# A change to a kernel

A Trainium2 kernel in Tile. Each change is traced through the code before it is run; then its result is given, and at the end why.

## The inputs

From the reference program:

~~~python
D_MODEL = 2048
BATCH = 1
SEQ = 256
DEPTH = 1
POOL_WINDOWS = (2, 4, 8, 16)
POOL_GROUPS = 4
POOL_WIDTH = D_MODEL // 2
POOL_GROUP_DIM = POOL_WIDTH // POOL_GROUPS
GLA_HEADS = 4
GLA_KEY_DIM = D_MODEL // 2
GLA_VALUE_DIM = D_MODEL
GLA_HEAD_K = GLA_KEY_DIM // GLA_HEADS
GLA_HEAD_V = GLA_VALUE_DIM // GLA_HEADS
GLA_GATE_RANK = 16
GLA_GATE_TAU = 16.0
GLA_CHUNK = 64
D_FF = -(-8 * D_MODEL // (3 * 256)) * 256
N_BRANCHES = 2
EPS = 1e-6
IN_SIZES = (POOL_WIDTH, GLA_KEY_DIM, GLA_KEY_DIM, GLA_VALUE_DIM, GLA_GATE_RANK, GLA_VALUE_DIM, N_BRANCHES * D_MODEL)
D_IN = sum(IN_SIZES)
kernel_name = "hybrid_pool_gla_gated_block"
_drawn_inputs = setup_inputs
def setup_inputs(seed: int = 0) -> dict:
    key = jax.random.key(seed)
    ks = jax.random.split(key, 20)
    f32 = jnp.float32
    L = DEPTH
    def nrm(k, shape, fan_in):
        return jax.random.normal(k, shape, f32) * (fan_in ** -0.5)
    def gain(k, shape):
        return 1.0 + 0.05 * jax.random.normal(k, shape, f32)
    return {
        "x": jax.random.normal(ks[0], (BATCH, SEQ, D_MODEL), f32),
        "norm_mix_pre": gain(ks[1], (L, D_MODEL)),
        "w_in": nrm(ks[2], (L, D_MODEL, D_IN), D_MODEL),
        "w_gate_up": nrm(ks[3], (L, GLA_GATE_RANK, GLA_KEY_DIM), GLA_GATE_RANK),
        "b_gate": 0.1 * jax.random.normal(ks[4], (L, GLA_KEY_DIM), f32),
        "w_pool": nrm(ks[5], (L, POOL_GROUPS, POOL_GROUP_DIM, POOL_GROUP_DIM), POOL_GROUP_DIM),
        "pool_scale": gain(ks[6], (L, POOL_WIDTH)),
        "gla_norm": gain(ks[7], (L, GLA_HEAD_V)),
        "w_branch_a": nrm(ks[8], (L, POOL_WIDTH, D_MODEL), POOL_WIDTH),
        "w_branch_b": nrm(ks[9], (L, GLA_VALUE_DIM, D_MODEL), GLA_VALUE_DIM),
        "b_branch_gates": 0.01 * jax.random.normal(ks[10], (L, N_BRANCHES, D_MODEL), f32),
        "w_out": nrm(ks[11], (L, D_MODEL, D_MODEL), D_MODEL),
        "norm_mix_post": gain(ks[12], (L, D_MODEL)),
        "norm_ffn_pre": gain(ks[13], (L, D_MODEL)),
        "w_ffn_gate": nrm(ks[14], (L, D_MODEL, D_FF), D_MODEL),
        "w_ffn_up": nrm(ks[15], (L, D_MODEL, D_FF), D_MODEL),
        "w_ffn_down": nrm(ks[16], (L, D_FF, D_MODEL), D_FF),
        "norm_ffn_post": gain(ks[17], (L, D_MODEL)),
    }
def setup_inputs(seed=0):
    import zlib
    import numpy as np
    out = dict(_drawn_inputs(seed))
    spreads = {}
    factors = {'b_gate': 2.943, 'b_branch_gates': 8.0}
    for name, (base, spread) in spreads.items():
        noise = np.random.default_rng([zlib.crc32(name.encode()), seed]).standard_normal(out[name].shape)
        drawn = base * np.exp(spread * noise) if base else spread * noise
        out[name] = __import__('jax').numpy.asarray(drawn.astype(out[name].dtype))
    for name, factor in factors.items():
        out[name] = (out[name] * factor).astype(out[name].dtype)
    return out
~~~

## The kernel

This version passes the check below. Lines that stand in the diff are not repeated here, as marked.

~~~python
from collections import deque
from contextlib import ExitStack
import concourse.bass as bass
import concourse.tile as tile
from concourse import mybir
from concourse._compat import with_exitstack
F32 = mybir.dt.float32
F32R = mybir.dt.float32r
I32 = mybir.dt.int32
AF = mybir.ActivationFunctionType
ALU = mybir.AluOpType
P = 128
T = 256
NT = T // P
D = 2048
DFF = 5632
HEADS = 4
DK = 256
DV = 512
RANK = 16
WINDOWS = (2, 4, 8, 16)
EPS = 1e-6
# ... lines 23 to 29 stand in the diff
def tile_hybrid_block(ctx: ExitStack, tc: tile.TileContext, *aps):
    (x, norm_mix_pre, w_in, w_gate_up, b_gate, w_pool, pool_scale, gla_norm, w_branch_a,
     w_branch_b, b_branch_gates, w_out, norm_mix_post, norm_ffn_pre, w_ffn_gate, w_ffn_up,
     w_ffn_down, norm_ffn_post, c_ident, c_mask, c_count, out) = aps
# ... lines 34 to 40 stand in the diff
    trp = ctx.enter_context(tc.tile_pool(name="trp", bufs=4, space=bass.MemoryType.PSUM))
    uid = [0]
    def nm(s):
        uid[0] += 1
        return f"{s}_{uid[0]}"
    def scratch():
        return scr.tile([P, CW], F32, tag="scr", name=nm("scr"))
    def bank():
        return trp.tile([P, CW], F32, tag="tr", name=nm("tr"))
    def f32(ap):
        return ap.bitcast(F32)
    xa = [one.tile([P, D], F32, tag=f"X{t}", name=f"x{t}") for t in range(NT)]
    ident = one.tile([P, P], F32, tag="ident", name="ident")
    masks = one.tile([P, 64 * len(LEVELS) + P], I32, tag="masks", name="masks")
# ... lines 55 to 66 stand in the diff
                    ("ps", pool_scale[0]), ("gn", gla_norm[0])):
        n = v.shape[0] // P
        act.dma_start(rows[at:at + n, :], v.rearrange("(k p) -> k p", p=P))
        col[name] = at
# ... lines 71 to 78 stand in the diff
        pe.transpose(dst, src, ident[:src.shape[0], :src.shape[0]])
    def rstd_of(ss, n, width, tag):
        m = st.tile([P, width], F32, tag="ms", name=nm("ms"))
        dve.tensor_scalar(m, ss, 1.0 / n, EPS, op0=ALU.mult, op1=ALU.add)
        r = one.tile([P, width], F32, tag=tag, name=nm(tag))
        pool.tensor_tensor(r, m, mhalf[:, :width], op=ALU.pow)
        return r
    class Act:
        def __init__(self, name, groups, tag):
            self.hi = [one.tile([P, 4, T], F32R, tag=f"{tag}{g}h", name=f"{name}{g}h") for g in range(groups)]
            self.lo = [one.tile([P, 4, T], F32R, tag=f"{tag}{g}l", name=f"{name}{g}l") for g in range(groups)]
        def split(self, g, sl, src, scale=None):
            hi, lo = self.hi[g][sl], self.lo[g][sl]
            if scale is None:
                act.activation(hi, src, AF.Copy)
                dve.tensor_tensor(lo, src, f32(hi), op=ALU.subtract)
# ... lines 95 to 107 stand in the diff
    def prepare(n):
        j, g = steps[n]
        r0 = (j.k0 + g * GK) * P
        raw = wp.tile([P, GK, CW + RANK], F32, tag="raw", name=nm("raw"))
        hi = wp.tile([P, GK, CW + RANK], F32R, tag="wh", name=nm("wh"))
        lo = wp.tile([P, GK, CW + RANK], F32R, tag="wl", name=nm("wl"))
        s = (slice(None), slice(None), slice(0, j.width))
        sync.dma_start(raw[s], j.w[r0:r0 + GK * P, j.c0:j.c0 + j.width].rearrange("(g p) c -> p g c", p=P))
# ... lines 116 to 134 stand in the diff
    ps0 = bank()
    transpose(ps0[:, :52], rows)
    dve.tensor_copy(cols, ps0[:, :52])
    hT = Act("h", 4, "A")
    def transpose_in(src, dst, kpair, name):
        ps = bank()
        v = ps.rearrange("p (k c) -> p k c", k=2)
        for i in range(2):
            k = kpair * 2 + i
            for t in range(NT):
                transpose(v[:, i, t * P:(t + 1) * P], src[t][:, k * P:(k + 1) * P])
# ... lines 146 to 195 stand in the diff
            dve.tensor_copy(dst[:, :, :sh], src[:, :, :sh])
            dve.tensor_tensor(dst[:, :, sh:], src[:, :, sh:], src[:, :, :T - sh], op=ALU.add)
            src, i, sh = dst, 1 - i, sh * 2
        d = bufs[i]
        dve.tensor_tensor(src[:, :, :w - 1], src[:, :, :w - 1],
                          counts[:, None, :w - 1].to_broadcast([P, 2, w - 1]), op=ALU.mult)
# ... lines 202 to 211 stand in the diff
        for i in range(2):
# ... lines 213 to 250 stand in the diff
        act.activation(s, s, AF.Exp, scale=-1.0)
        act.activation(s, s, AF.Ln, bias=1.0)
# ... lines 253 to 268 stand in the diff
                for h in LEVELS + (P,):
                    for p in range(2):
                        bg.append(lambda h=h, p=p: gla_level(h, p))
        return done
# ... lines 273 to 282 stand in the diff
        v = ps.rearrange("p (a c) -> p a c", a=4)
        for a in range(2):
            for t in range(NT):
                for k in range(2):
                    pe.matmul(v[:, a * 2 + t, :], kT[:, a * 2 + k, t * P:(t + 1) * P],
                              qT[:, a * 2 + k, t * P:(t + 1) * P], start=k == 0, stop=k == 1)
        eye = masks[:, 64 * len(LEVELS):]
        dve.copy_predicated(ad, eye[:, None, :].to_broadcast([P, 4, P]), v)
    def gla_level(h, p):
        qT, kT, kb, qb, ad = (gl[x, p] for x in ("q", "k", "kb", "qb", "ad"))
        pp, ss = gl["P"][p], gl["S"][p]
        def halves(a):
            r = a.rearrange("p k (b two h) -> p (k b) two h", two=2, h=h)
            return r[:, :, 0, :], r[:, :, 1, :]
        q_up = halves(qT)[1]
        k_lo = halves(kT)[0]
        b_lo = halves(kb)[0]
        p_lo, p_up = halves(pp)
        s_lo, s_up = halves(ss)
        qv = qb.rearrange("p k (b h) -> p (k b) h", h=h)
        act.activation(qv, p_up, AF.Exp, scale=1.0 / TAU)
        dve.tensor_tensor(qv, qv, q_up, op=ALU.mult)
        if h > 1:
            act.activation(b_lo, s_lo, AF.Exp, scale=1.0 / TAU)
            dve.tensor_tensor(b_lo, b_lo, k_lo, op=ALU.mult)
        if h < P:
            nb = 4 * T // (2 * h)
            dve.tensor_tensor(s_lo, s_lo, p_up[:, :, h - 1:h].to_broadcast([P, nb, h]), op=ALU.add)
            dve.tensor_tensor(p_up, p_up, p_lo[:, :, h - 1:h].to_broadcast([P, nb, h]), op=ALU.add)
        ps = bank()
        if h < P:
            for a in range(2):
                for t in range(NT):
                    for k in range(2):
                        c = (a * 2 + t) * 64
                        pe.matmul(ps[:, c:c + 64], kb[:, a * 2 + k, t * P:(t + 1) * P],
                                  qb[:, a * 2 + k, t * 64:(t + 1) * 64], start=k == 0, stop=k == 1)
            m = masks[:, LEVELS.index(h) * 64:(LEVELS.index(h) + 1) * 64]
            b = 64 // h
            mv = m.rearrange("p (b h) -> p b h", h=h)[:, None].to_broadcast([P, 4, b, h])
            av = ad.rearrange("p a (b two h) -> p a b two h", two=2, h=h)[:, :, :, 1, :]
            dve.copy_predicated(av, mv, ps[:, :256].rearrange("p (a b h) -> p a b h", a=4, h=h))
        else:
            for a in range(2):
# ... lines 327 to 352 stand in the diff
        r = st.tile([P, 1], F32, tag="rso", name=nm("rso"))
# ... lines 354 to 363 stand in the diff
            for k in range(2):
                for t in range(NT):
# ... lines 366 to 376 stand in the diff
                act.activation(ya[t][:, n * CW:(n + 1) * CW], j.ps[t], AF.Copy)
        return done
    def broadcast(v):
        b = st.tile([P, CW], F32, tag="bc", name=nm("bc"), bufs=3)
# ... lines 381 to 387 stand in the diff
                if which == 0:
                    g = scratch()
                else:
                    if gb[t] is None:
                        gb[t] = one.tile([P, D], F32, tag=f"X{t}", name=f"gb{t}")
                    g = gb[t][:, c]
                dve.scalar_tensor_tensor(g, j.ps[t], rz(t), bc, op0=ALU.mult, op1=ALU.add)
                act.activation(g, g, AF.Sigmoid)
                if which == 0:
                    dve.tensor_tensor(ya[t][:, c], ya[t][:, c], g, op=ALU.mult)
# ... lines 398 to 404 stand in the diff
            for t in range(NT):
                dve.tensor_tensor(gb[t][:, c], gb[t][:, c], j.ps[t], op=ALU.mult)
                dve.tensor_tensor(ya[t][:, c], ya[t][:, c], gb[t][:, c], op=ALU.add)
            to_operand(mix["m"], n, [ya[t][:, c] for t in range(NT)])
        return done
    def to_operand(dst, g, nat):
        for i in range(2):
            ps = bank()
            v = ps.rearrange("p (k c) -> p k c", k=2)
            for k in range(2):
                for t in range(NT):
                    transpose(v[:, k, t * P:(t + 1) * P], nat[t][:, (i * 2 + k) * P:(i * 2 + k + 1) * P])
            dst.split(g, (slice(None), slice(i * 2, i * 2 + 2), slice(None)), v)
# ... lines 418 to 561 stand in the diff
_OUTS = [((1, T, D), "float32")]
def _constants():
    import numpy as np
    j = np.arange(P)[:, None]
    i = np.arange(64)[None, :]
    m = [(j // h == 2 * (i // h)) for h in LEVELS] + [np.eye(P, dtype=bool)]
    ident = np.eye(P, dtype=np.float32)
    counts = np.tile((np.float32(1.0) / np.arange(1, 17, dtype=np.float32))[None, :], (P, 1))
    return {"ident": ident, "mask": np.concatenate(m, axis=1).astype(np.int32), "count": counts}
def kernel(**inputs):
    import numpy as _np
    import concourse.bacc as _bacc
    import concourse.tile as _tile
    from concourse import mybir as _mybir
    from concourse.bass_utils import run_bass_kernel_spmd as _run
    nc = _bacc.Bacc("TRN2", target_bir_lowering=False, num_devices=1)
    arrays, args = {}, []
    for name, a in [(n, _np.ascontiguousarray(inputs[n])) for n in _INS] + list(_constants().items()):
        arrays[f"in_{name}_dram"] = a
        args.append(nc.dram_tensor(f"in_{name}_dram", a.shape, _mybir.dt.from_np(a.dtype), kind="ExternalInput").ap())
    for i, (shape, dtype) in enumerate(_OUTS):
        dt = _mybir.dt.from_np(_np.dtype(dtype))
        args.append(nc.dram_tensor(f"out_{i}_dram", shape, dt, kind="ExternalOutput").ap())
    with _tile.TileContext(nc) as tc:
        tile_hybrid_block(tc, *args)
    r = _run(nc, [arrays], core_ids=[0])
    got = tuple(r.results[0][f"out_{i}_dram"] for i in range(len(_OUTS)))
    return got[0]
~~~

## The check

Each version is built for the chip and then run in the instruction-level simulator with its race detector on. The run must end, and the outputs must be finite and agree with the reference within bounds. A version can fail by a data race, a semaphore race, a deadlock, NaN or inf, wrong values, a read of memory that it has not written, or a refusal by the build. The simulator fills memory that was never written with NaN and refuses most reads of bytes that still belong to an earlier tile. Tile gives a tile its slot at its first write; tiles of one tag take their slots in the order in which the code first writes them, while other ready work may be reordered; a deadlock over slots is found when the kernel is built.

## Change 1, to the kernel above

~~~diff
--- before.py
+++ after.py
@@ -23,7 +23,9 @@
 TAU = 16.0
 CW = 512
 GK = 2
+BUFS = 4
 OFF_P, OFF_Q, OFF_K, OFF_V, OFF_G, OFF_R, OFF_GA = 0, 1024, 2048, 3072, 5120, 5136, 7184
+WARM = 9
 LEVELS = (1, 2, 4, 8, 16, 32, 64)
 C_ID, C_MASK, C_EYE, C_CNT = 0, 512, 512 + 64 * len(LEVELS), 0
 @with_exitstack
@@ -34,7 +36,7 @@
     nc = tc.nc
     act, dve, pool, pe, sync = nc.scalar, nc.vector, nc.gpsimd, nc.tensor, nc.sync
     one = ctx.enter_context(tc.tile_pool(name="one", bufs=1))
-    wp = ctx.enter_context(tc.tile_pool(name="wp", bufs=4))
+    wp = ctx.enter_context(tc.tile_pool(name="wp", bufs=BUFS))
     scr = ctx.enter_context(tc.tile_pool(name="scr", bufs=5))
     st = ctx.enter_context(tc.tile_pool(name="st", bufs=4))
     acc = ctx.enter_context(tc.tile_pool(name="acc", bufs=4, space=bass.MemoryType.PSUM))
@@ -55,12 +57,8 @@
     counts = one.tile([P, 16], F32, tag="counts", name="counts")
     rows = one.tile([52, P], F32, tag="rows", name="rows")
     cols = one.tile([P, 52], F32, tag="cols", name="cols")
-    wgu = one.tile([RANK, 1024], F32, tag="wgu", name="wgu")
     mhalf = one.tile([P, 4], F32, tag="mhalf", name="mhalf")
     sync.dma_start(ident, c_ident)
-    for t in range(NT):
-        for h in range(2):
-            sync.dma_start(xa[t][:, h * 1024:(h + 1) * 1024], x[0, t * P:(t + 1) * P, h * 1024:(h + 1) * 1024])
     at = 0
     col = {}
     for name, v in (("pre", norm_mix_pre[0]), ("ffn", norm_ffn_pre[0]), ("bg", b_gate[0]),
@@ -71,8 +69,12 @@
         at += n
     act.dma_start(masks, c_mask)
     act.dma_start(counts, c_count)
-    act.dma_start(wgu, w_gate_up[0])
     pool.memset(mhalf, -0.5)
+    warm = scratch()
+    dve.memset(warm, 0.0)
+    wps = bank()
+    for _ in range(WARM):
+        pe.matmul(wps[:, :P], warm[:, :P], warm[:, :P], start=True, stop=True)
     def column(name, k):
         return cols[:, col[name] + k:col[name] + k + 1]
     def transpose(dst, src):
@@ -95,13 +97,17 @@
             else:
                 act.activation(hi, src, AF.Copy, scale=scale)
                 dve.scalar_tensor_tensor(lo, src, scale, f32(hi), op0=ALU.mult, op1=ALU.subtract)
-        def get(self, k, t):
-            s = (slice(None), k % 4, slice(t * P, (t + 1) * P))
+        def get(self, k, t=None):
+            s = (slice(None), k % 4, slice(0, T) if t is None else slice(t * P, (t + 1) * P))
             return self.hi[k // 4][s], self.lo[k // 4][s]
     class Job:
-        def __init__(self, w, lhs, kt, c0, width, done, k0=0):
+        def __init__(self, w, lhs, kt, c0, done, width=CW, k0=0, across=False, head=0, tail=0):
             self.w, self.lhs, self.kt, self.c0, self.width, self.done, self.k0 = w, lhs, kt, c0, width, done, k0
-            self.ps = None
+            self.across, self.groups, self.ps, self.extra = across, kt // GK, None, None
+            both = tuple(range(NT))
+            self.units = [(g, (t,)) for t in both for g in range(head)]
+            self.units += [(g, both) for g in range(head, self.groups - tail)]
+            self.units += [(g, (t,)) for t in both for g in range(self.groups - tail, self.groups)]
     jobs = []
     bg = deque()
     ready = {}
@@ -116,19 +122,30 @@
         act.activation(hi[s], raw[s], AF.Copy)
         dve.tensor_tensor(lo[s], raw[s], f32(hi[s]), op=ALU.subtract)
         ready[n] = (hi, lo)
-    def multiply(n):
+    def multiply(n, ts):
         j, g = steps[n]
-        hi, lo = ready.pop(n)
+        hi, lo = ready[n]
         if j.ps is None:
             j.ps = [acc.tile([P, CW], F32, tag="acc", name=nm("acc")) for _ in range(NT)]
             j.extra = [bank() for _ in range(NT)] if j.width > CW else None
         for i in range(GK):
             k = g * GK + i
             first, last = k == 0, k == j.kt - 1
-            for t in range(NT):
-                ah, al = j.lhs.get(k, t)
-                for part, (c, e) in enumerate([(j.width - CW, j.width)] + ([(0, j.width - CW)] if j.extra else [])):
-                    dst = j.extra[t][:, :e - c] if part else j.ps[t]
+            if j.across:
+                ah, al = j.lhs().get(k)
+                for c in range(4):
+                    dst = j.ps[c // 2][:, c % 2 * T:(c % 2 + 1) * T]
+                    wh, wl = hi[:, i, c * P:(c + 1) * P], lo[:, i, c * P:(c + 1) * P]
+                    pe.matmul(dst, wh, ah, start=first and c % 2 == 0, stop=False)
+                    pe.matmul(dst, wl, ah, start=False, stop=False)
+                    pe.matmul(dst, wh, al, start=False, stop=last and c % 2 == 1)
+                continue
+            for t in ts:
+                ah, al = j.lhs().get(k, t)
+                parts = [(j.ps[t], j.width - CW, j.width)]
+                if j.extra:
+                    parts.append((j.extra[t][:, :j.width - CW], 0, j.width - CW))
+                for dst, c, e in parts:
                     pe.matmul(dst, ah, hi[:, i, c:e], start=first, stop=False)
                     pe.matmul(dst, ah, lo[:, i, c:e], start=False, stop=False)
                     pe.matmul(dst, al, hi[:, i, c:e], start=False, stop=last)
@@ -146,50 +163,47 @@
         for i in range(2):
             k = kpair * 2 + i
             dst.split(k // 4, (slice(None), k % 4, slice(None)), v[:, i, :], scale=column(name, k))
-    ss0 = one.tile([P, NT], F32, tag="ss0", name="ss0")
     rs = {}
+    part0 = one.tile([P, NT, 4], F32, tag="part0", name="part0")
+    def squares(src, part, ts, cs):
+        for t in ts:
+            for c in cs:
+                act.activation(scratch(), src[t][:, c * CW:(c + 1) * CW], AF.Square, accum_out=part[:, t, c:c + 1])
+    def total(part, ts, tag):
+        w = len(ts)
+        ss = st.tile([P, w], F32, tag="ss", name=nm("ss"))
+        dve.tensor_reduce(ss, part[:, ts[0]:ts[0] + w, :], axis=mybir.AxisListType.X, op=ALU.add)
+        return rstd_of(ss, D, w, tag)
+    def along(r, tag):
+        ps = bank()
+        for t in range(NT):
+            transpose(ps[:, t * P:(t + 1) * P], r[t].to_broadcast([P, P]))
+        rb = one.tile([P, T], F32, tag=tag, name=nm(tag))
+        act.activation(rb, ps[:, :T], AF.Copy)
+        return rb
     def first_rstd():
-        for t in range(NT):
-            for h in range(4):
-                pass
-        junk = [scratch() for _ in range(NT)]
-        part = st.tile([P, NT, 4], F32, tag="part", name="part0")
-        for t in range(NT):
-            for h in range(4):
-                act.activation(junk[t], xa[t][:, h * CW:(h + 1) * CW], AF.Square, accum_out=part[:, t, h:h + 1])
-        dve.tensor_reduce(ss0, part, axis=mybir.AxisListType.X, op=ALU.add)
-        rs["z"] = rstd_of(ss0, D, NT, "rstd0")
-        rq = one.tile([P, NT], F32, tag="rstdq", name="rstdq")
-        dve.tensor_scalar(rq, rs["z"], DK ** -0.5, None, op0=ALU.mult)
-        rs["q"] = rq
+        r = total(part0, (0, 1), "rstd0")
+        rs["z"] = [r[:, t:t + 1] for t in range(NT)]
+    def first_along():
+        rs["zb"] = along(rs["z"], "rb")
     def rz(t, which="z"):
-        return rs[which][:, t:t + 1]
-    def to_natural(j, which="z"):
-        r = []
-        for t in range(NT):
-            s = scratch()
-            act.activation(s, j.ps[t], AF.Copy, scale=rz(t, which))
-            r.append(s)
-        return r
+        return rs[which][t]
+    def over_k(rb):
+        return rb[:, None, :].to_broadcast([P, 2, T])
+    def two(ap):
+        return ap.rearrange("p (k c) -> p k c", k=2)
     yT = Act("y", 2, "B")
     def pool_done(n):
-        def done(j):
-            nat = to_natural(j)
+        def done(j, ts):
             for gg in range(2):
-                g = n * 2 + gg
-                bg.append(lambda g=g, gg=gg, nat=nat: pool_group(g, gg, nat))
-        return done
-    def pool_group(g, gg, nat):
+                pt = one.tile([P, 2, 2, T], F32, tag=f"K{gg}", name=nm("pt"))
+                dve.tensor_tensor(pt[:, 0], two(j.ps[gg]), over_k(rs["zb"]), op=ALU.mult)
+                bg.append(lambda g=n * 2 + gg, pt=pt: pool_group(g, pt))
+        return done
+    def pool_group(g, pt):
         w = WINDOWS[g]
-        ps = bank()
-        v = ps.rearrange("p (k c) -> p k c", k=2)
-        for i in range(2):
-            for t in range(NT):
-                transpose(v[:, i, t * P:(t + 1) * P], nat[t][:, (gg * 2 + i) * P:(gg * 2 + i + 1) * P])
-        pt = one.tile([P, 2, 2, T], F32, tag=f"K{g % 2}", name=nm("pt"))
         qt = one.tile([P, 2, T], F32, tag=f"Q{g % 2}", name=nm("qt"))
         xs, bufs = pt[:, 0], [pt[:, 1], qt]
-        act.activation(xs, v, AF.Copy)
         src, i, sh = xs, 0, 1
         while sh < w:
             dst = bufs[i]
@@ -202,10 +216,9 @@
         dve.scalar_tensor_tensor(d[:, :, w - 1:], src[:, :, w - 1:], 1.0 / w, xs[:, :, w - 1:],
                                  op0=ALU.mult, op1=ALU.subtract)
         dve.tensor_tensor(d[:, :, :w - 1], src[:, :, :w - 1], xs[:, :, :w - 1], op=ALU.subtract)
-        wt = scratch().rearrange("p (k c) -> p k c", k=2)
-        sync.dma_start(wt, w_pool[0, g].rearrange("(k p) c -> p k c", p=P))
-        po = bank()
-        o = po.rearrange("p (k c) -> p k c", k=2)
+        wt = two(scratch())
+        act.dma_start(wt, w_pool[0, g].rearrange("(k p) c -> p k c", p=P))
+        o = two(bank())
         for i in range(2):
             for k in range(2):
                 pe.matmul(o[:, i, :], wt[:, k, i * P:(i + 1) * P], d[:, k, :], start=k == 0, stop=k == 1)
@@ -213,38 +226,51 @@
             kk = g * 2 + i
             yT.split(kk // 4, (slice(None), kk % 4, slice(None)), o[:, i, :], scale=column("ps", kk))
     ra = [None] * NT
-    va = [None] * NT
     gl = {}
+    GROWS = 96
     def r_done(n):
-        def done(j):
+        def done(j, ts):
             for t in range(NT):
                 if ra[t] is None:
                     ra[t] = one.tile([P, D], F32, tag=f"R{t}", name=f"r{t}")
                 act.activation(ra[t][:, n * CW:(n + 1) * CW], j.ps[t], AF.Silu, scale=rz(t))
             if n == 0:
-                glow = one.tile([P, NT, RANK], F32, tag="glow", name="glow")
+                glow = one.tile([P, NT, GROWS], F32, tag="glow", name="glow")
+                pool.memset(glow, 0.0)
                 for t in range(NT):
-                    act.activation(glow[:, t, :], j.extra[t][:, :RANK], AF.Copy, scale=rz(t))
+                    act.activation(glow[:, t, :].rearrange("p (a b) -> p a b", a=3)[:, :, :RANK],
+                                   j.extra[t][:, None, :RANK].to_broadcast([P, 3, RANK]), AF.Copy, scale=rz(t))
+                bg.append(gates_weights)
                 bg.append(lambda: gates_low(glow))
-        return done
+            if n == 3:
+                for p in range(2):
+                    bg.append(lambda p=p: log_sigmoid(p))
+        return done
+    def gates_weights():
+        raw = one.tile([GROWS, 1024], F32, tag="K1", name="wgu")
+        pool.memset(raw, 0.0)
+        for a in range(3):
+            act.dma_start(raw[a * 32:a * 32 + RANK, :], w_gate_up[0])
+        w = one.tile([GROWS, 1024], F32R, tag="K0", name="wgs")
+        act.activation(w, raw, AF.Copy)
+        dve.tensor_tensor(w[32:64], raw[32:64], f32(w[32:64]), op=ALU.subtract)
+        gl["w"] = w
     def gates_low(glow):
         ps = bank()
         for t in range(NT):
-            transpose(ps[:RANK, t * P:(t + 1) * P], glow[:, t, :])
-        gT = one.tile([RANK, T], F32, tag="gT", name="gT")
-        dve.tensor_copy(gT, ps[:RANK, :T])
+            transpose(ps[:GROWS, t * P:(t + 1) * P], glow[:, t, :])
+        gT = one.tile([GROWS, T], F32R, tag="gT", name="gT")
+        act.activation(gT, ps[:GROWS, :T], AF.Copy)
+        dve.tensor_tensor(gT[64:], ps[64:GROWS, :T], f32(gT[64:]), op=ALU.subtract)
         gl["P"] = [one.tile([P, 4, T], F32, tag=f"B{2 + p}h", name=f"P{p}") for p in range(2)]
         gl["S"] = [one.tile([P, 4, T], F32, tag=f"B{2 + p}l", name=f"S{p}") for p in range(2)]
         for p in range(2):
             for i in range(2):
-                ps = bank()
+                v = two(bank())
                 for k in range(2):
                     kk = p * 4 + i * 2 + k
-                    pe.matmul(ps[:, k * T:(k + 1) * T], wgu[:, kk * P:(kk + 1) * P], gT, start=True, stop=True)
-                    dve.tensor_scalar(gl["P"][p][:, i * 2 + k, :], ps[:, k * T:(k + 1) * T], column("bg", kk), None,
-                                      op0=ALU.add)
-        for p in range(2):
-            bg.append(lambda p=p: log_sigmoid(p))
+                    pe.matmul(v[:, k, :], gl["w"][:, kk * P:(kk + 1) * P], gT, start=True, stop=True)
+                    dve.tensor_scalar(gl["P"][p][:, i * 2 + k, :], v[:, k, :], column("bg", kk), None, op0=ALU.add)
     def log_sigmoid(p):
         u, s = gl["P"][p], gl["S"][p]
         act.activation(s, u, AF.Abs)
@@ -253,16 +279,13 @@
         dve.scalar_tensor_tensor(u, u, 0.0, s, op0=ALU.min, op1=ALU.subtract)
         pool.memset(s, 0.0)
     def qk_done(which, n):
-        def done(j):
-            nat = to_natural(j, "q" if which == "q" else "z")
-            dst = one.tile([P, 4, T], F32, tag=f"B{n}{'h' if which == 'q' else 'l'}", name=f"{which}T{n}")
-            gl[which, n] = dst
-            for t in range(NT):
-                ps = bank()
-                v = ps.rearrange("p (k c) -> p k c", k=4)
-                for k in range(4):
-                    transpose(v[:, k, :], nat[t][:, k * P:(k + 1) * P])
-                dve.tensor_copy(dst[:, :, t * P:(t + 1) * P], v)
+        def done(j, ts):
+            if n == 0:
+                gl[which] = one.tile([P, 8, T], F32, tag=f"X{int(which == 'k')}", name=f"{which}T")
+            for i in range(2):
+                dve.tensor_tensor(gl[which][:, n * 4 + i * 2:n * 4 + i * 2 + 2, :], two(j.ps[i]), over_k(rs["zb"]),
+                                  op=ALU.mult)
+            gl[which, n] = gl[which][:, n * 4:n * 4 + 4, :]
             if which == "k" and n == 1:
                 for p in range(2):
                     bg.append(lambda p=p: gla_start(p))
@@ -273,10 +296,9 @@
     def gla_start(p):
         qT, kT = gl["q", p], gl["k", p]
         ad = one.tile([P, 4, P], F32, tag=f"AD{p}", name=f"ad{p}")
-        ax = one.tile([P, 2, P], F32, tag=f"AX{p}", name=f"ax{p}")
         kb = one.tile([P, 4, T], F32, tag=f"K{p}", name=f"kb{p}")
         qb = one.tile([P, 4, P], F32, tag=f"Q{p}", name=f"qb{p}")
-        gl["ad", p], gl["ax", p], gl["kb", p], gl["qb", p] = ad, ax, kb, qb
+        gl["ad", p], gl["kb", p], gl["qb", p] = ad, kb, qb
         pool.memset(ad, 0.0)
         dve.tensor_copy(kb, kT)
         ps = bank()
@@ -327,26 +349,32 @@
                 for k in range(2):
                     pe.matmul(ps[:, a * P:(a + 1) * P], kb[:, a * 2 + k, :P], qb[:, a * 2 + k, :],
                               start=k == 0, stop=k == 1)
-            dve.tensor_copy(gl["ax", p], ps[:, :T].rearrange("p (a c) -> p a c", a=2))
+            d = one.tile([P, 4, P], F32R, tag=f"Q{p}", name=f"dh{p}")
+            e = one.tile([P, 8, P], F32R, tag=f"K{p}", name=f"dl{p}")
+            f = DK ** -0.5
+            for hi, lo, src in ((d, e[:, :4], ad), (e[:, 4:6], e[:, 6:], two(ps[:, :T]))):
+                act.activation(hi, src, AF.Copy, scale=f)
+                dve.scalar_tensor_tensor(lo, src, f, f32(hi), op0=ALU.mult, op1=ALU.subtract)
+            gl["diag", p], gl["cross", p] = (d, e[:, :4]), (e[:, 4:6], e[:, 6:])
     def v_done(n):
-        def done(j):
-            for t in range(NT):
-                if va[t] is None:
-                    va[t] = one.tile([P, D], F32, tag=f"X{t}", name=f"v{t}")
-                act.activation(va[t][:, n * CW:(n + 1) * CW], j.ps[t], AF.Copy, scale=rz(t))
-            if n == 3:
-                for h in range(HEADS):
-                    for t in range(NT):
-                        bg.append(lambda h=h, t=t: gla_out(h, t))
-                    bg.append(lambda h=h: gla_transpose(h))
-        return done
-    def gla_out(h, t):
+        def done(j, ts):
+            v = one.tile([P, NT, 2, CW], F32R, tag=f"X{n % 2}", name=f"v{n}")
+            for t in range(NT):
+                act.activation(v[:, t, 0], j.ps[t], AF.Copy, scale=rz(t))
+                dve.scalar_tensor_tensor(v[:, t, 1], j.ps[t], rz(t), f32(v[:, t, 0]), op0=ALU.mult, op1=ALU.subtract)
+            for t in range(NT):
+                bg.append(lambda t=t: gla_out(n, t, v))
+            bg.append(lambda: gla_transpose(n))
+        return done
+    def gla_out(h, t, v):
         p, a = divmod(h, 2)
         c = slice(h * DV, (h + 1) * DV)
         ps = bank()
-        if t:
-            pe.matmul(ps, gl["ax", p][:, a, :], va[0][:, c], start=True, stop=False)
-        pe.matmul(ps, gl["ad", p][:, a * 2 + t, :], va[t][:, c], start=not t, stop=True)
+        terms = ([(gl["cross", p], a, 0)] if t else []) + [(gl["diag", p], a * 2 + t, t)]
+        for n, ((hi, lo), s, tj) in enumerate(terms):
+            pe.matmul(ps, hi[:, s, :], v[:, tj, 0], start=n == 0, stop=False)
+            pe.matmul(ps, hi[:, s, :], v[:, tj, 1], start=False, stop=False)
+            pe.matmul(ps, lo[:, s, :], v[:, tj, 0], start=False, stop=n == len(terms) - 1)
         ss = st.tile([P, 1], F32, tag="sso", name=nm("sso"))
         act.activation(scratch(), ps, AF.Square, accum_out=ss)
         m = st.tile([P, 1], F32, tag="mso", name=nm("mso"))
@@ -354,10 +382,10 @@
         dve.tensor_scalar(m, ss, 1.0 / DV, EPS, op0=ALU.mult, op1=ALU.add)
         pool.tensor_tensor(r, m, mhalf[:, :1], op=ALU.pow)
         dve.scalar_tensor_tensor(ra[t][:, c], ps, r, ra[t][:, c], op0=ALU.mult, op1=ALU.mult)
-    oT_ = {}
+    oT = {}
     def gla_transpose(h):
-        if not oT_:
-            oT_["o"] = Act("o", 4, "B")
+        if not oT:
+            oT["o"] = Act("o", 4, "B")
         for i in range(2):
             ps = bank()
             v = ps.rearrange("p (k c) -> p k c", k=2)
@@ -366,11 +394,11 @@
                     c0 = h * DV + (i * 2 + k) * P
                     transpose(v[:, k, t * P:(t + 1) * P], ra[t][:, c0:c0 + P])
             for k in range(2):
-                oT_["o"].split(h, (slice(None), i * 2 + k, slice(None)), v[:, k, :], scale=column("gn", i * 2 + k))
+                oT["o"].split(h, (slice(None), i * 2 + k, slice(None)), v[:, k, :], scale=column("gn", i * 2 + k))
     ya = [None] * NT
     gb = [None] * NT
     def ya_done(n):
-        def done(j):
+        def done(j, ts):
             for t in range(NT):
                 if ya[t] is None:
                     ya[t] = one.tile([P, D], F32, tag=f"Y{t}", name=f"ya{t}")
@@ -381,7 +409,7 @@
         act.dma_start(b, v[None, :].to_broadcast([P, CW]))
         return b
     def gate_done(which, n):
-        def done(j):
+        def done(j, ts):
             bc = broadcast(b_branch_gates[0, which, n * CW:(n + 1) * CW])
             c = slice(n * CW, (n + 1) * CW)
             for t in range(NT):
@@ -398,7 +426,7 @@
         return done
     mix = {}
     def yb_done(n):
-        def done(j):
+        def done(j, ts):
             if not mix:
                 mix["m"] = Act("m", 4, "A")
             c = slice(n * CW, (n + 1) * CW)
@@ -418,144 +446,170 @@
     xr = [None] * NT
     mg = [None] * NT
     h2 = {}
+    bcs = {}
     part1 = one.tile([P, NT, 4], F32, tag="part1", name="part1")
     part2 = one.tile([P, NT, 4], F32, tag="part2", name="part2")
     def out_done(n):
-        def done(j):
+        def done(j, ts):
             c = slice(n * CW, (n + 1) * CW)
-            bc = broadcast(norm_mix_post[0, c])
-            for t in range(NT):
+            if n not in bcs:
+                bcs[n] = broadcast(norm_mix_post[0, c])
+            for t in ts:
                 if mg[t] is None:
                     mg[t] = one.tile([P, D], F32, tag=f"R{t}", name=f"mg{t}")
                     xr[t] = one.tile([P, D], F32, tag=f"X{t}", name=f"xr{t}")
                     sync.dma_start(xr[t], x[0, t * P:(t + 1) * P, :])
                 act.activation(scratch(), j.ps[t], AF.Square, accum_out=part1[:, t, n:n + 1])
-                dve.tensor_tensor(mg[t][:, c], j.ps[t], bc, op=ALU.mult)
-            if n == 3:
-                first_residual()
-        return done
-    def first_residual():
-        ss = one.tile([P, NT], F32, tag="ss1", name="ss1")
-        dve.tensor_reduce(ss, part1, axis=mybir.AxisListType.X, op=ALU.add)
-        r1 = rstd_of(ss, D, NT, "rstd1")
-        h2["h"] = Act("h2", 4, "B")
-        for n in range(4):
-            c = slice(n * CW, (n + 1) * CW)
-            for t in range(NT):
-                dve.scalar_tensor_tensor(xr[t][:, c], mg[t][:, c], r1[:, t:t + 1], xr[t][:, c],
-                                         op0=ALU.mult, op1=ALU.add)
-            for i in range(2):
-                transpose_in(xr, h2["h"], n * 2 + i, "ffn")
-        for n in range(4):
-            c = slice(n * CW, (n + 1) * CW)
-            for t in range(NT):
-                act.activation(scratch(), xr[t][:, c], AF.Square, accum_out=part2[:, t, n:n + 1])
-        ss2 = one.tile([P, NT], F32, tag="ss2", name="ss2")
-        dve.tensor_reduce(ss2, part2, axis=mybir.AxisListType.X, op=ALU.add)
-        rs["f"] = rstd_of(ss2, D, NT, "rstd2")
+                dve.tensor_tensor(mg[t][:, c], j.ps[t], bcs[n], op=ALU.mult)
+                if n == 3:
+                    first_residual(t)
+        return done
+    def first_residual(t):
+        r = total(part1, (t,), f"rstd1{t}")
+        if not h2:
+            h2["h"] = Act("h2", 4, "B")
+            rs["f"] = [None] * NT
+        bg.append(lambda: None)
+        for c in range(4):
+            bg.append(lambda c=c: residual_part(t, c, r))
+        bg.append(lambda: squares(xr, part2, (t,), range(4)))
+        bg.append(lambda: second_rstd(t))
+    def residual_part(t, c, r):
+        s = slice(c * CW, (c + 1) * CW)
+        dve.scalar_tensor_tensor(xr[t][:, s], mg[t][:, s], r, xr[t][:, s], op0=ALU.mult, op1=ALU.add)
+        ps = bank()
+        for i in range(4):
+            k = c * 4 + i
+            v = ps[:, i * P:(i + 1) * P]
+            transpose(v, xr[t][:, k * P:(k + 1) * P])
+            h2["h"].split(c, (slice(None), i, slice(t * P, (t + 1) * P)), v, scale=column("ffn", k))
+    def second_rstd(t):
+        rs["f"][t] = total(part2, (t,), f"rstd2{t}")
+        if t == NT - 1:
+            rs["fb"] = along(rs["f"], "rb")
     sil = {}
     fa = {}
     ff = [None] * NT
     part3 = one.tile([P, NT, 4], F32, tag="part3", name="part3")
     def ffn_gate_done(m):
-        def done(j):
+        def done(j, ts):
             for t in range(NT):
                 s = scratch()
-                act.activation(s, j.ps[t], AF.Silu, scale=rz(t, "f"))
+                if j.across:
+                    dve.tensor_tensor(two(s), two(j.ps[t]), over_k(rs["fb"]), op=ALU.mult)
+                    act.activation(s, s, AF.Silu)
+                else:
+                    act.activation(s, j.ps[t], AF.Silu, scale=rz(t, "f"))
                 sil[m, t] = s
         return done
     def ffn_up_done(m):
-        def done(j):
+        def done(j, ts):
             part, g = divmod(m, 4)
             if g == 0:
                 fa[part] = Act(f"f{part}", 4, "A")
             nat = []
             for t in range(NT):
                 s = sil.pop((m, t))
-                dve.scalar_tensor_tensor(s, j.ps[t], rz(t, "f"), s, op0=ALU.mult, op1=ALU.mult)
+                dve.tensor_tensor(s, j.ps[t], s, op=ALU.mult)
                 nat.append(s)
-            to_operand(fa[part], g, nat)
+                if j.across:
+                    fa[part].split(g, (slice(None), slice(t * 2, t * 2 + 2), slice(None)), two(s))
+            if not j.across:
+                to_operand(fa[part], g, nat)
         return done
     def down_done(part, n):
-        def done(j):
+        def done(j, ts):
             c = slice(n * CW, (n + 1) * CW)
-            for t in range(NT):
+            if part == 2 and ("f", n) not in bcs:
+                bcs["f", n] = broadcast(norm_ffn_post[0, c])
+            for t in ts:
                 if ff[t] is None:
                     ff[t] = one.tile([P, D], F32, tag=f"Y{t}", name=f"ff{t}")
                 if part == 0:
-                    act.activation(ff[t][:, c], j.ps[t], AF.Copy)
-                else:
-                    dve.tensor_tensor(ff[t][:, c], ff[t][:, c], j.ps[t], op=ALU.add)
+                    act.activation(ff[t][:, c], j.ps[t], AF.Copy, scale=rz(t, "f"))
+                    continue
+                dve.scalar_tensor_tensor(ff[t][:, c], j.ps[t], rz(t, "f"), ff[t][:, c], op0=ALU.mult, op1=ALU.add)
                 if part == 2:
-                    act.activation(scratch(), ff[t][:, c], AF.Square, accum_out=part3[:, t, n:n + 1])
-            if part == 2:
-                bc = broadcast(norm_ffn_post[0, c])
-                for t in range(NT):
-                    dve.tensor_tensor(ff[t][:, c], ff[t][:, c], bc, op=ALU.mult)
-            if part == 2 and n == 3:
-                finish()
-        return done
-    def finish():
-        ss = one.tile([P, NT], F32, tag="ss3", name="ss3")
-        dve.tensor_reduce(ss, part3, axis=mybir.AxisListType.X, op=ALU.add)
-        r3 = rstd_of(ss, D, NT, "rstd3")
+                    squares(ff, part3, (t,), (n,))
+                    dve.tensor_tensor(ff[t][:, c], ff[t][:, c], bcs["f", n], op=ALU.mult)
+                    if n == 3:
+                        finish(t)
+        return done
+    def finish(t):
+        r = total(part3, (t,), f"rstd3{t}")
         for n in range(4):
             c = slice(n * CW, (n + 1) * CW)
-            for t in range(NT):
-                dve.scalar_tensor_tensor(xr[t][:, c], ff[t][:, c], r3[:, t:t + 1], xr[t][:, c],
-                                         op0=ALU.mult, op1=ALU.add)
-                sync.dma_start(out[0, t * P:(t + 1) * P, c], xr[t][:, c])
+            dve.scalar_tensor_tensor(xr[t][:, c], ff[t][:, c], r, xr[t][:, c], op0=ALU.mult, op1=ALU.add)
+            sync.dma_start(out[0, t * P:(t + 1) * P, c], xr[t][:, c])
     KT = D // P
     wi = w_in[0]
-    class Later:
-        def __init__(self, find):
-            self.find = find
-        def get(self, k, t):
-            return self.find().get(k, t)
+    def h():
+        return hT
+    def project(off, n, done, **kw):
+        jobs.append(Job(wi, h, KT, off + n * CW, done, **kw))
     for n in range(2):
-        jobs.append(Job(wi, hT, KT, OFF_P + n * CW, CW, pool_done(n)))
-    jobs.append(Job(wi, hT, KT, OFF_G, CW + RANK, r_done(0)))
+        project(OFF_P, n, pool_done(n), across=True)
+    jobs.append(Job(wi, h, KT, OFF_G, r_done(0), width=CW + RANK))
     for n in range(1, 4):
-        jobs.append(Job(wi, hT, KT, OFF_R + n * CW, CW, r_done(n)))
-    for n in range(4):
-        jobs.append(Job(w_branch_a[0], yT, 8, n * CW, CW, ya_done(n)))
+        project(OFF_R, n, r_done(n))
     for which, off in (("q", OFF_Q), ("k", OFF_K)):
         for n in range(2):
-            jobs.append(Job(wi, hT, KT, off + n * CW, CW, qk_done(which, n)))
+            project(off, n, qk_done(which, n), across=True)
     for n in range(4):
-        jobs.append(Job(wi, hT, KT, OFF_V + n * CW, CW, v_done(n)))
+        jobs.append(Job(w_branch_a[0], lambda: yT, 8, n * CW, ya_done(n)))
+    for n in range(4):
+        project(OFF_V, n, v_done(n))
     for which in range(2):
         for n in range(4):
-            jobs.append(Job(wi, hT, KT, OFF_GA + which * D + n * CW, CW, gate_done(which, n)))
+            project(OFF_GA + which * D, n, gate_done(which, n))
     for n in range(4):
-        jobs.append(Job(w_branch_b[0], Later(lambda: oT_["o"]), KT, n * CW, CW, yb_done(n)))
+        jobs.append(Job(w_branch_b[0], lambda: oT["o"], KT, n * CW, yb_done(n)))
     for n in range(4):
-        jobs.append(Job(w_out[0], Later(lambda: mix["m"]), KT, n * CW, CW, out_done(n)))
+        jobs.append(Job(w_out[0], lambda: mix["m"], KT, n * CW, out_done(n), tail=4 * (n == 3)))
     chunks = DFF // CW
     for part in range(3):
         ms = range(part * 4, min(part * 4 + 4, chunks))
         for m in ms:
-            jobs.append(Job(w_ffn_gate[0], Later(lambda: h2["h"]), KT, m * CW, CW, ffn_gate_done(m)))
-            jobs.append(Job(w_ffn_up[0], Later(lambda: h2["h"]), KT, m * CW, CW, ffn_up_done(m)))
+            kw = dict(across=True) if m else {}
+            jobs.append(Job(w_ffn_gate[0], lambda: h2["h"], KT, m * CW, ffn_gate_done(m), head=4 * (m == 0), **kw))
+            jobs.append(Job(w_ffn_up[0], lambda: h2["h"], KT, m * CW, ffn_up_done(m), **kw))
         for n in range(4):
-            jobs.append(Job(w_ffn_down[0], Later(lambda part=part: fa[part]), 4 * len(ms), n * CW, CW,
-                            down_done(part, n), k0=part * 16))
-    steps = [(j, g) for j in jobs for g in range(j.kt // GK)]
-    AHEAD = 3
-    for n in range(AHEAD):
-        prepare(n)
-    for kp in range(8):
-        transpose_in(xa, hT, kp, "pre")
-    for n, (j, g) in enumerate(steps):
-        if n + AHEAD < len(steps):
-            prepare(n + AHEAD)
-        multiply(n)
-        if n == 1:
-            first_rstd()
-        if g == j.kt // GK - 1:
-            j.done(j)
-        elif bg:
-            bg.popleft()()
+            jobs.append(Job(w_ffn_down[0], lambda part=part: fa[part], 4 * len(ms), n * CW, down_done(part, n),
+                            k0=part * 16, tail=4 * (part == 2 and n == 3)))
+    steps = [(j, g) for j in jobs for g in range(j.groups)]
+    prepared = released = 0
+    def prepare_to(n):
+        nonlocal prepared
+        while prepared < min(n, len(steps)):
+            prepare(prepared)
+            prepared += 1
+    for c in range(4):
+        for t in range(NT):
+            s = slice(c * CW, (c + 1) * CW)
+            sync.dma_start(xa[t][:, s], x[0, t * P:(t + 1) * P, s])
+        if c < 3:
+            prepare_to(c + 1)
+    for c in range(4):
+        bg.append(lambda c=c: squares(xa, part0, (0, 1), (c,)))
+    bg.append(first_rstd)
+    bg.append(first_along)
+    transpose_in(xa, hT, 0, "pre")
+    at = 0
+    for j in jobs:
+        for u, (g, ts) in enumerate(j.units):
+            n = at + g
+            prepare_to(released + BUFS)
+            if n < 7:
+                transpose_in(xa, hT, n + 1, "pre")
+            multiply(n, ts)
+            if ts[-1] == NT - 1:
+                del ready[n]
+                released += 1
+            if all(later[0] < g or ts[0] not in later[1] for later in j.units[u + 1:]):
+                j.done(j, ts)
+            elif bg:
+                bg.popleft()()
+        at += j.groups
 _INS = ["x", "norm_mix_pre", "w_in", "w_gate_up", "b_gate", "w_pool", "pool_scale", "gla_norm",
         "w_branch_a", "w_branch_b", "b_branch_gates", "w_out", "norm_mix_post", "norm_ffn_pre",
         "w_ffn_gate", "w_ffn_up", "w_ffn_down", "norm_ffn_post"]
~~~

### Trace

1. Hunks in order.
- Constants: `BUFS = 4`, `WARM = 9`; pool `wp` keeps 4 slots per tag.
- `wgu` is removed, and the `x` loads move later.
- Warm-up: one `scratch()`, one `bank()`, nine matmuls.
- `Act.get` with optional `t`. `Job` gains `across`, `head`, `tail` and `units`.
- `multiply(n, ts)`: an across form writes two 256-column halves of each `acc` bank.
- `squares`, `total`, `along`; `rs` becomes lists plus `zb`/`fb`.
- Pool branch: `pt` in K0/K1 is written from `j.ps`. The gates use 96 rows in K0, K1, `glow`, `gT`.
- q/k in X0/X1 as [P, 8, T]. `ax` is dropped, and the split `d`/`e` go in Q{p}/K{p}. `v` is a per-head tile in X{n%2}.
- Residual, second norm and finish are split per `t`, the first two queued on `bg`.
- The FFN gate and up jobs go across except m = 0. The driver loops over `j.units`.

2. Warm-up. `dve.memset(warm, 0.0)` writes what `warm[:, :P]` reads, and `wps` is never read. Its bank belongs to the rotating `trp` pool, so the next tenant waits for release. Closed.

3. Across accumulation. Bank 0 holds c = 0 and c = 1. Does c = 1 without `start` add to stale data? The Trainium skill's PSUM page says a `first_mm` matmul clears the bits of the whole 2 KiB bank over its quadrants, and a later matmul without it overwrites where the bit is clear. With k = 0, c = 0 starts and clears; c = 1 has `start=False`, finds clear bits and overwrites. Its next two matmuls add. c = 2 and 3 repeat this in the other bank. The c = 0 half has its bits set and is not cleared again. Closed by `start=first and c % 2 == 0`.

4. Weight slots. `prepare_to(released + BUFS)` allows steps released..released+3.
- Ordinary unit: step n is multiplied, deleted, and n+4 takes its slot next trip.
- Head of 4: t = 0 uses g 0..3 with `released` fixed, and all four are prepared. t = 1 at g 0 deletes the first, so g 4 can come in.
- Tail of 4 with 8 groups: four released, g 4..7 prepared. With the 6 groups of the last down job: two released, g 2..5 prepared.

No slot cycle.

5. The `done` test. Tail job: at t = 0, g = 7 the later units are (4..7, (1,)), and 0 is not in any, so `done(j, (0,))` runs. At t = 1, g = 4 the later unit (5, (1,)) makes the test false, so `bg` is popped. Head: t = 0, g = 3 sees (4, both), which is false. The test is right, and a unit that runs `done` does not pop.

6. First job. `bg` starts with four squares, `first_rstd`, `first_along`: six items popped after u = 0..5. `pool_done(0)` at u = 7 reads `rs["zb"]`, which exists. `transpose_in(..., n + 1)` for n < 7 writes pair n+1 before step n+1 reads it. Closed.

7. Tags K and Q. Pool groups 0 and 1 are popped in job 1 at u = 0, 1, before `pool_done(1)` rewrites K0/K1. Groups 2 and 3 go in job 2, before `gates_weights` (job 3, u = 0) and `gates_low` (u = 1). `raw` and `w` are 1024 × 4 = 4096 bytes, as is `pt`. `log_sigmoid` is queued by `r_done(3)` and popped in q job 0.

8. Gates arithmetic. `raw` rows 0, 32, 64 onward each hold 16 weight rows, the rest zero. `w` is hi, lo, hi; `gT` is hi, hi, lo. The product is hi·hi + lo·hi + hi·lo. The start partitions 32 and 64 match between both inputs of each subtract. Closed.

9. Does `v_done(0)` take X0 while `qT` still has reads ahead? `qk_done("k", 1)` leaves 2 starts + 8 levels × 2 = 18 items. The four ya jobs have 4 units each and pop 3 each: 12. The v job 0 pops 6 more by u = 5, and `v_done(0)` runs at u = 7. All 18 are out. `oT` over B0/B1 follows the ya reads of `yT`, and over B2/B3 follows the levels. `d` and `e` replace `qb` and `kb` after the last matmul that reads them. Both carry `f = DK ** -0.5`, which replaces the old q scale. Each later v job appends 3 items against 7 pops, so `bg` drains early in the gate jobs, and `yb_done` and the out jobs before n = 3 add nothing.

10. The residual handover. Out job n = 3 has units u0..3 both, u4..7 t = 0 (g 4..7), u8..11 t = 1.
- u7: `done(j, (0,))` queues 7 items: the empty lambda, (0,c0), (0,c1), (0,c2), (0,c3), squares 0, rstd 0.
- u8, u9, u10 pop the empty one, (0,c0), (0,c1).
- u11: `done(j, (1,))` appends empty, (1,c0)..(1,c3), squares 1, rstd 1. Queue: (0,c2), (0,c3), squares 0, rstd 0, then those seven.

11. FFN gate m = 0 has `head=4`. Does each unit find its part of `h2`?
- u0 (t0, g0) reads k 0, 1: (0,c0) was emitted. Pop (0,c2).
- u1 reads k 2, 3; pop (0,c3). u2 reads k 4, 5 of c1; pop squares 0. u3 reads k 6, 7; pop rstd 0.
- u4 is (g 0, t 1): `ah, al = j.lhs().get(k, t)` reads `h2` group 0, k 0 and 1, columns 128..255. The only writer is `h2["h"].split(c, (slice(None), i, slice(t * P, (t + 1) * P)), ...)` in `residual_part(1, 0)`. Ahead of it in the queue is still the empty lambda, which is popped after u4.
- u5 (g 1) reads group 0 again; only afterwards is (1,c0) popped.
- u6 (g 2) reads k 4, 5 of c1; (1,c1) is popped after it. u7 (g 3) is the first t = 1 unit whose part exists.

12. Does anything else write those bytes under `h2`? `first_residual(t)` only creates the `Act`; the old `transpose_in(xr, h2["h"], ...)` is gone. The group 0 tiles sit in B0h/B0l, taken by `residual_part(0, 0)`, which wrote columns 0..127 only. Columns 128..255 still hold `oT` group 0. Scheduling cannot help: the writer comes later in traced order, so it is ordered after the read, not before it.

13. Remaining places. The gate's last pops u4..u10 are exactly seven, so `rs["f"][1]` and `fb` exist at `done` on u11. `ffn_up_done` drops the row scale, and `down_done` restores it with `rz(t, "f")`. The final job needs no queued work: `finish(t)` runs inside `done`. Growth in SBUF is small beside the removed `wgu` and `ax` tiles.

14. Ranking. The accumulation halves, weight slots and tag reuse close. The one certain fault, on every schedule, is step 11: three t = 1 units of the first FFN gate job read `h2` halves that no instruction has yet written and that still hold `oT`'s data. The forecast is a refused read at that matmul; wrong values would be the result only if the read were let through.

Verdict before the run: it reads memory that it has not written, or goes out of bounds (chance of passing: 6 in 100).

### Result

The version read memory that it had not written, or went out of bounds.

~~~text
RuntimeError: Attempt to read data for sbuf tensor h20h_6399 (id: 935) accessed memory that's potentially conflicting with
  - o0h_3360 (line 90, id: 418)
~~~

## Trying a fix

Step 11 found this: `h20h` is the hi tile of `h2` group 0 and `o0h` is `oT`'s. `residual_part(1, 0)` must be popped before u4, `residual_part(1, 1)` before u6. Both empty entries go; dropping either alone leaves the first part late.

~~~diff
--- before.py
+++ after.py
@@ -470,5 +470,4 @@
             h2["h"] = Act("h2", 4, "B")
             rs["f"] = [None] * NT
-        bg.append(lambda: None)
         for c in range(4):
             bg.append(lambda c=c: residual_part(t, c, r))
~~~

Three t = 0 parts leave during u8..u10 of the out job. The gate job pops the fourth, squares 0 and rstd 0 by u2, then the t = 1 parts after u3, u4, u5 and u6, ahead of their readers u4, u6, u8 and u10. rstd 1 leaves after u8, before `done` at u11. No tile is added. The remaining risk is a later fault or wrong FFN values that this refusal hid. Chance of passing: 88 in 100.

The patched version passed the check.

The pass confirms in the simulator that all t = 1 parts now come before their readers, and the check found no second fault behind the refusal; the patched version was not run on a chip. The patch cures the order and keeps `head=4` and the split per `t`. It gives up the delay that the empty entries put between each `total` and its first residual part, one unit for t = 0 and two for t = 1, and (1,c0) leaves directly before u4, with no entry to spare.

## Why change 1 failed

An operand's writer must be traced before its reader. A read traced first is not held back for a later write, so it gets whatever the bytes held. The rule comes from the code and the message. The earlier kernel emitted all of `first_residual()` inside `done`, before any FFN gate unit. A chip would multiply stale `oT` data for tokens 128 to 255 (not run).

The trace in hindsight. Step 11 decided it, resting on the queue of step 10, and step 12 predicted the conflict with `oT`. Recounted, exactly three units read early. The seven pops u4 to u10 of step 13 and the 18 entries of step 9 also hold.

The run settles that the checker refuses this read. The patched version keeps the across accumulation, the `units` order and the tag reuse, and its pass settles those for the simulator only. The finding rested on no left-out line.

To carry over. When work is fed through a queue that pops one entry per unit and the units are reordered per half, number each entry's pop and check that the entry writing an operand leaves before the first unit that reads it, counting empty and statistics entries ahead of it.
